# A change to a kernel

A Trainium2 kernel in raw Bass. Each change is traced through the code before it is run; then its result is given, and at the end why.

## The inputs

From the reference program:

~~~python
D_MODEL = 1024
BATCH = 1
SEQ = 1024
DEPTH = 1
GRID_W = 64
CTX_LEN = 256
RET_HEADS = 4
RET_DV = D_MODEL // (2 * RET_HEADS)
RET_DK = RET_DV // 2
HG_HEADS = 4
HG_DV = D_MODEL // (2 * HG_HEADS)
HG_DK = HG_DV
RET_QK_W = RET_HEADS * RET_DK
RET_V_W = RET_HEADS * RET_DV
HG_K_W = HG_HEADS * HG_DK
HG_V_W = HG_HEADS * HG_DV
PROJ_WIDTHS = (RET_QK_W, RET_QK_W, RET_V_W, RET_V_W, HG_K_W, HG_K_W, HG_K_W, HG_V_W, HG_V_W)
PROJ_W = sum(PROJ_WIDTHS)
CHUNK = 64
ROPE_BASE = 10000.0
EPS = 1e-6
N_EXPERTS = 32
TOP_K = 4
D_FF = D_MODEL
SWIGLU_LIMIT = 7.0
SWIGLU_ALPHA = 1.702
MOE_BLOCK = 128
kernel_name = "hybrid_retention_hgrn2_moe_dit"
_drawn_inputs = setup_inputs
def setup_inputs(seed: int = 0) -> dict:
    key = jax.random.key(seed)
    ks = jax.random.split(key, 20)
    f32 = jnp.float32
    sd = D_MODEL ** -0.5
    nrm = lambda k, s: jax.random.normal(k, s, f32)
    return {
        "x": nrm(ks[0], (BATCH, SEQ, D_MODEL)),
        "c": nrm(ks[1], (BATCH, D_MODEL)),
        "ctx": nrm(ks[2], (BATCH, CTX_LEN, D_MODEL)),
        "c_ctx": nrm(ks[3], (D_MODEL,)),
        "w_ada": nrm(ks[4], (DEPTH, D_MODEL, 6 * D_MODEL)) * sd,
        "b_ada": nrm(ks[5], (DEPTH, 6 * D_MODEL)) * 0.02,
        "norm_mix_w": 1.0 + 0.02 * nrm(ks[6], (DEPTH, D_MODEL)),
        "norm_ffn_w": 1.0 + 0.02 * nrm(ks[7], (DEPTH, D_MODEL)),
        "w_in": nrm(ks[8], (DEPTH, D_MODEL, PROJ_W)) * sd,
        "w_out": nrm(ks[9], (DEPTH, D_MODEL, D_MODEL)) * sd,
        "hg_lb": nrm(ks[10], (DEPTH + 1, 2, HG_K_W)) * 0.5,
        "hg_norm_w": 1.0 + 0.02 * nrm(ks[11], (DEPTH, HG_DV)),
        "router_w": nrm(ks[12], (DEPTH, D_MODEL, N_EXPERTS)) * sd,
        "router_b": nrm(ks[13], (DEPTH, N_EXPERTS)) * 0.01,
        "w1": nrm(ks[14], (DEPTH, N_EXPERTS, D_MODEL, 2 * D_FF)) * sd,
        "b1": nrm(ks[15], (DEPTH, N_EXPERTS, 2 * D_FF)) * 0.02,
        "w2": nrm(ks[16], (DEPTH, N_EXPERTS, D_FF, D_MODEL)) * (D_FF ** -0.5),
        "b2": nrm(ks[17], (DEPTH, N_EXPERTS, D_MODEL)) * 0.02,
        "norm_final_w": 1.0 + 0.02 * nrm(ks[18], (D_MODEL,)),
    }
def setup_inputs(seed=0):
    import zlib
    import numpy as np
    out = dict(_drawn_inputs(seed))
    spreads = {}
    factors = {'hg_lb': 2.714,
     'hg_norm_w': 2.982,
     'router_b': 2.855,
     'b1': 6.587,
     'b2': 8.0,
     'norm_final_w': 2.874}
    for name, (base, spread) in spreads.items():
        noise = np.random.default_rng([zlib.crc32(name.encode()), seed]).standard_normal(out[name].shape)
        drawn = base * np.exp(spread * noise) if base else spread * noise
        out[name] = jnp.asarray(drawn.astype(out[name].dtype))
    for name, factor in factors.items():
        out[name] = (out[name] * factor).astype(out[name].dtype)
    return out
~~~

## The kernel

This version passes the check below. Parts that the changes do not touch are left out, as marked.

~~~python
from contextlib import ExitStack
import numpy as np
import concourse.bass as bass
from concourse import mybir
F32 = mybir.dt.float32
F32R = mybir.dt.float32r
U32 = mybir.dt.uint32
I32 = mybir.dt.int32
ALU = mybir.AluOpType
ACT = mybir.ActivationFunctionType
AX = mybir.AxisListType
P = 128
D = 1024
KT = D // P
CTX, SEQ = 256, 1024
CT, LT = CTX // P, SEQ // P
NT = CT + LT
N = CTX + SEQ
HEADS = 4
RDK = 64
HALF = RDK // 2
ADA = 6 * D
NE = 32
TOPK = 4
EPS = 1e-6
# ... lines 26 to 29 left out
SLOTS = 4
WSLOT = 2048
TASKS = NT + LT // 2
# ... lines 33 to 67 left out
def alone(engine, passed):
    engine.sem_inc(passed, 1)
class Steps:
    def __init__(self, engine, sem, base=0):
        self.engine, self.sem, self.base, self.n = engine, sem, base, 0
    def did(self, ins):
        self.n += 1
        ins.then_inc(self.sem, 1)
        return self.n
    def wait(self, n=None):
        self.engine.wait_ge(self.sem, self.base + (self.n if n is None else n))
    def link(self, ins):
        self.did(ins)
        self.wait()
class Machine:
    def __init__(self, nc, ctx):
        self.nc, self.ctx, self.sems = nc, ctx, []
    def sb(self, name, shape, dt=F32):
        return self.ctx.enter_context(self.nc.sbuf_tensor(name, shape, dt))
# ... lines 87 to 90 left out
    def ps(self, name, shape=(P, 512), dt=F32):
        return self.ctx.enter_context(self.nc.psum_tensor(name, list(shape), dt))
    def sem(self, name):
        self.sems.append(self.ctx.enter_context(self.nc.semaphore(name)))
        return self.sems[-1]
# ... lines 96 to 111 left out
        ms = t.sb("ms", [P, NT])
# ... lines 113 to 125 left out
        squared = t.sem("squared")
        ms_ready = t.sem("ms_ready")
        root_ready = t.sem("root_ready")
        normed = t.sem("normed")
        turned = t.sem("turned")
# ... lines 131 to 143 left out
        ident = keep["ident"]
# ... lines 145 to 271 left out
        mm = pe.matmul(out, uT[:, k, tile * P:(tile + 1) * P], w[:, k, cols], start=(k == 0), stop=(k == KT - 1))
    return mm
def hgrn2(nc, m, dram, keep):
    with ExitStack() as ctx:
# ... lines 276 to 278 left out
        NL = len(LEVELS)
# ... lines 280 to 291 left out
        gate = t.sb("h_gate", [P, LT, P])
        sigg = t.sb("h_sigg", [P, LT, P])
        ktok = [t.sb(f"h_ktok{d}", [P, NT, P]) for d in range(2)]
        state = [t.sb(f"h_state{d}", [P, LT + 1, P]) for d in range(2)]
        total = t.sb("h_total", [P, 2, NT])
        st = [t.sb(f"h_st{i}", [P, P]) for i in range(2)]
        o = sigg
        sq = t.sb("h_sq", [P, P])
        ms = t.sb("h_ms", [P, LT])
# ... lines 301 to 307 left out
        ps = [t.ps(f"h_ps{i}") for i in range(4)]
        po = t.ps("h_po")
        tb = [t.ps("h_tb"), po]
# ... lines 311 to 313 left out
        S = {x: t.sem("h_" + x) for x in names}
        slots, landed, released = keep["slots"], keep["landed"], keep["released"]
        staged = [t.sem(f"h_staged{i}") for i in range(2)]
        uT, ident = keep["uT"], keep["ident"]
        W = [slots[i][:].rearrange("p (k n) -> p k n", k=KT) for i in range(4)]
# ... lines 319 to 321 left out
        RNG = [(0, CTX), (CTX, CTX + 512), (CTX + 512, N)]
        FREE_AT = 1 + 3 * NL + 2
        U_FREE = [FREE_AT + 2, FREE_AT + 6]
        STATES_AT = 1 + 3 * NL + 2 * (LT + 1)
# ... lines 326 to 331 left out
        def _(sp):
# ... lines 333 to 337 left out
            with sp.Fori(0, HEADS) as h:
                at = [sp.snap(h * P + x) for x in (O_ZF, O_ZB, O_HQ, O_HV, O_HG)]
                at_r = [sp.snap(h * P + O_RV), sp.snap(h * RDK + O_RQ), sp.snap(h * RDK + O_RK), sp.snap(h * P + O_RG)]
                at_tasks = sp.snap(h * TASKS)
# ... lines 342 to 366 left out
        def _(pe):
            pe.wait_ge(keep["u_ready"], 2 * KT)
            with pe.Fori(0, HEADS) as h:
                def tasks(ns):
                    for n in ns:
# ... lines 372 to 377 left out
                        if n < NT:
                            mm = project(pe, pj[n % 2][:, 0:256], uT, n, W[3], slice(0, 256))
                        else:
                            for i in range(2):
                                mm = project(pe, pj[n % 2][:, i * P:(i + 1) * P], uT, CT + 2 * (n - NT) + i, W[2], slice(P, 2 * P))
# ... lines 383 to 386 left out
                for d in range(2):
                    for j, (a, z) in enumerate(RNG):
# ... lines 389 to 391 left out
                        for k in range(KT):
                            mm = pe.matmul(pj[n % 2][:, 0:z - a], W[0][:, k, d * P:(d + 1) * P], uT[:, k, a:z], start=(k == 0), stop=(k == KT - 1))
                        mm.then_inc(S["z_done"], 1)
                pe.wait_ge(landed[1], h * 32 + (L + 32))
                for j in range(2):
                    pe.wait_ge(S["z_sig"], h * 6 + (5 + j))
                    for k in range(KT):
                        mm = pe.matmul(pj[j][:], W[1][:, k, 0:P], uT[:, k, RNG[j + 1][0]:RNG[j + 1][1]], start=(k == 0), stop=(k == KT - 1))
                    mm.then_inc(S["q_done"], 1)
                for g in range(3):
# ... lines 402 to 405 left out
                    for i in range(min(4, NT - 4 * g)):
                        mm = project(pe, pj[g % 2][:, i * P:(i + 1) * P], uT, 4 * g + i, W[1], slice(P, 2 * P))
                    mm.then_inc(S["v_done"], 1)
                pe.wait_ge(landed[2], h * 16 + (L + 16))
                for g in range(2):
                    pe.wait_ge(S["v_ready"], h * 3 + (g + 2))
                    for i in range(4):
                        mm = project(pe, pj[(g + 1) % 2][:, i * P:(i + 1) * P], uT, CT + 4 * g + i, W[2], slice(0, P))
                    mm.then_inc(S["g_done"], 1)
                tasks(range(0, 2))
                for d in range(2):
                    pe.wait_ge(S["dec_ready"], h * 4 + (d + 1))
                    pe.wait_ge(S["o_ready"], h * LT)
                    for g in range(3):
# ... lines 420 to 424 left out
                        for i in range(min(4, NT - 4 * g)):
                            c = 4 * g + i
                            tt = pe.transpose(tb[n % 2][:, i * P:(i + 1) * P], kdec[d][:, c * P:(c + 1) * P], ident[:])
                        tt.then_inc(S["turned"], 1)
                for d in range(2):
                    for g in range(3):
# ... lines 431 to 436 left out
                        for i in range(min(4, NT - 4 * g)):
                            c = 4 * g + i
                            mm = pe.matmul(ps[bank][:, i * P:(i + 1) * P], ktok[d][:, c, :], val[:, c, :], start=True, stop=True)
# ... lines 440 to 442 left out
                def scores(half, i):
                    j = HT * half + i
                    bank = ps[2 * (j % 2)], ps[2 * (j % 2) + 1]
                    if j >= 2:
                        pe.wait_ge(S["dve"], h * STEPS + PICKED[j - 2])
                    if i == 0:
                        pe.wait_ge(S["lev_ready"], h * 2 + (half + 1))
                    c = slice(i * P, (i + 1) * P)
                    pe.matmul(bank[0][:, 0:P], wk[:, NL, c], q[:, j * P:(j + 1) * P], start=True, stop=True)
                    for l, hl in enumerate(LEVELS[:2]):
                        for a in range(0, P, 2 * hl):
                            for key_at, query_at in ((a, a + hl), (a + hl, a)):
                                pe.matmul(bank[0][key_at:key_at + hl, query_at:query_at + hl], wk[:, l, i * P + key_at:i * P + key_at + hl],
                                          wq[:, l, i * P + query_at:i * P + query_at + hl], start=True, stop=True)
                    for r in range(1, NM):
                        mm = pe.matmul(bank[r // 4][:, (r % 4) * P:(r % 4 + 1) * P], wk[:, r + 1, c], wq[:, r + 1, c], start=True, stop=True)
                    mm.then_inc(S["s_done"], 1)
                def output(j):
# ... lines 461 to 465 left out
                    for d in range(2):
                        mm = pe.matmul(out, qdec[d][:, j * P:(j + 1) * P], state[d][:, j, :], start=False, stop=(d == 1))
# ... lines 468 to 479 left out
        def _(act):
            with act.Fori(0, HEADS) as h:
                at_o = act.snap(h * P + HEADS * P)
# ... lines 483 to 526 left out
                def square(half):
# ... lines 528 to 533 left out
                    act.activation(ms[:, half * HT:(half + 1) * HT], ms[:, half * HT:(half + 1) * HT], ACT.Sqrt).then_inc(S["root_ready"], 1)
                def take(n):
                    act.wait_ge(S["task_done"], h * TASKS + (n + 1))
                    act.wait_ge(staged[n % 2], h * (8 * TASKS) + 16 * (n // 2))
                    act.activation(stage[n % 2][:], pj[n % 2][:, 0:256], ACT.Copy).then_inc(S["task_taken"], 1)
# ... lines 539 to 551 left out
                act.wait_ge(S["o_ready"], h * LT + LT)
                alone(act, S["a_passed"])
                act.dma_start(dram["merged"].rearrange("(i p) n -> p i n", p=P)[:, :, bass.ds(at_o, P)], o[:]).then_inc(S["o_out"], 16)
        @block.gpsimd
        def _(g):
            with g.Fori(0, HEADS) as h:
                c3 = lambda x, a=0, z=N: x[:, a:z].rearrange("p (i n) -> p i n", n=P)
                g.wait_ge(S["cumulated"], h * 2 + 1)
                g.wait_ge(S["u_done"], h * 6)
                g.tensor_tensor(c3(kdec[0]), c3(cum[0])[:, :, P - 1:P].to_broadcast((P, NT, P)), c3(cum[0]), ALU.subtract).then_inc(S["pool_sub"], 1)
# ... lines 562 to 564 left out
                g.tensor_tensor(c3(qdec[1], 0, SEQ), c3(cumb, CTX)[:, :, P - 1:P].to_broadcast((P, LT, P)), c3(cum[1], CTX), ALU.subtract).then_inc(S["pool_sub"], 1)
                for half in range(2):
                    g.wait_ge(S["s_done"], h * LT + half * HT)
                    for l, hl in enumerate(LEVELS):
# ... lines 569 to 571 left out
                        k4, q4 = view(wk[:, l, :]), view(wq[:, l, :])
# ... lines 573 to 578 left out
        def _(v):
            v.wait_ge(keep["lb_ready"], 2)
            c = Steps(v, S["bounds"])
            for n, (src, sign) in enumerate([(keep["lb"], 1.0), (keep["oml"], 1.0), (keep["oml"], -1.0)]):
                v.tensor_scalar(bound[:, :, :, n], src[:].rearrange("p (d h) -> p h d", d=2), sign, None, ALU.mult).then_inc(keep["bound_part"], 1)
            v.wait_ge(keep["bound_part"], 3)
            v.wait_ge(S["const_in"], 48)
            with v.Fori(0, HEADS) as h:
                c = Steps(v, S["dve"], h * STEPS)
                v.wait_ge(S["logf"], h * 2)
                v.tensor_copy(bnd[:], bound[:, bass.ds(h, 1), :, :].rearrange("p a d n -> p (a d) n")).then_inc(S["bounds"], 1)
# ... lines 590 to 599 left out
                for g in range(2):
                    v.wait_ge(S["g_sig"], h * 2 + (g + 1))
                    v.tensor_tensor(gate[:, 4 * g:4 * g + 4, :], pj[(g + 1) % 2][:].rearrange("p (i n) -> p i n", i=4), sigg[:, 4 * g:4 * g + 4, :], ALU.mult).then_inc(S["gate_ready"], 1)
                v.wait_ge(S["gate_ready"], h * 2 + 2)
                c.link(v.tensor_tensor(gate[:], gate[:], nw[:].unsqueeze(1).to_broadcast((P, LT, P)), ALU.mult))
# ... lines 605 to 609 left out
                def levels(half):
                    lo = half * HN
                    v.wait_ge(S["s_done"], h * LT + half * HT)
                    k0, k1 = (key[d][:, CTX + lo:CTX + lo + HN] for d in range(2))
                    c.did(v.tensor_tensor(wk[:, NL, :], k0, k1, ALU.add))
                    for l, hl in enumerate(LEVELS):
# ... lines 616 to 618 left out
                        c.did(v.tensor_tensor(k4[:, :, 0], k4[:, :, 0], view(k0)[:, :, 0], ALU.mult))
                        c.did(v.tensor_tensor(k4[:, :, 1], k4[:, :, 1], view(k1)[:, :, 1], ALU.mult))
                        v.wait_ge(S["lev_exp"], h * (4 * NL) + (half * 2 * NL + 2 * l + 2))
                        x = v.tensor_tensor(wq[:, l, :], wq[:, l, :], q[:, lo:lo + HN], ALU.mult)
                        if l < NL - 1:
                            c.did(x)
                        else:
                            x.then_inc(S["lev_ready"], 1)
                def states():
                    v.wait_ge(S["exped"], h * 6 + 6)
                    v.wait_ge(S["o_done"], h * LT)
                    U = lambda i: ps[i // 4][:, (i % 4) * P:(i % 4 + 1) * P]
                    v.wait_ge(S["u_done"], h * 6 + 3)
                    c.link(v.tensor_copy(state[0][:, LT, :], U(0)))
                    c.link(v.scalar_tensor_tensor(state[0][:, 0, :], state[0][:, LT, :], total[:, 0, 1:2], U(1), ALU.mult, ALU.add))
                    for j in range(LT - 1):
                        c.link(v.scalar_tensor_tensor(state[0][:, j + 1, :], state[0][:, j, :], total[:, 0, CT + j:CT + j + 1], U(CT + j), ALU.mult, ALU.add))
                    v.wait_ge(S["u_done"], h * 6 + 6)
                    U = lambda i: ps[(3 + i // 4) % 4][:, (i % 4) * P:(i % 4 + 1) * P]
                    c.link(v.tensor_copy(state[1][:, LT, :], U(1)))
                    c.link(v.scalar_tensor_tensor(state[1][:, LT - 1, :], state[1][:, LT, :], total[:, 1, 0:1], U(0), ALU.mult, ALU.add))
                    for j in range(LT - 1, 0, -1):
                        c.link(v.scalar_tensor_tensor(state[1][:, j - 1, :], state[1][:, j, :], total[:, 1, CT + j:CT + j + 1], U(CT + j), ALU.mult, ALU.add))
                def pick(j):
                    v.wait_ge(S["s_done"], h * LT + (j + 1))
                    c.did(v.tensor_tensor(picked[:, 0:4, :], ps[2 * (j % 2)][:].rearrange("p (r n) -> p r n", r=4), masks[:, 0:4, :], ALU.mult))
                    c.link(v.tensor_tensor(picked[:, 4:NM, :], ps[2 * (j % 2) + 1][:, 0:(NM - 4) * P].rearrange("p (r n) -> p r n", n=P), masks[:, 4:NM, :], ALU.mult))
                    if j >= 2:
                        v.wait_ge(S["o_done"], h * LT + (j - 1))
                    v.tensor_reduce(st[j % 2][:], picked[:].rearrange("p r n -> p n r"), AX.X, ALU.add).then_inc(S["st_ready"], 1)
                    v.wait_ge(S["st_ready"], h * LT + (j + 1))
                    assert c.n == PICKED[j], (c.n, j)
                def finish(half):
                    sl = slice(half * HT, half * HT + HT)
                    v.wait_ge(S["squared"], h * LT + (half + 1) * HT)
                    v.tensor_scalar(ms[:, sl], ms[:, sl], 1.0 / P, EPS, ALU.mult, ALU.add).then_inc(S["ms_ready"], 1)
                    v.wait_ge(S["root_ready"], h * 2 + (half + 1))
                    c.link(v.reciprocal(ms[:, sl], ms[:, sl]))
                    for j in range(half * HT, half * HT + HT):
                        v.scalar_tensor_tensor(o[:, j, :], po[:, (j % HT) * P:(j % HT + 1) * P], ms[:, j:j + 1], gate[:, j, :], ALU.mult, ALU.mult).then_inc(S["o_ready"], 1)
                levels(0)
                states()
                assert c.n == STATES_AT, c.n
                for j in range(HT):
                    pick(j)
                levels(1)
                pick(HT)
                finish(0)
                for j in range(HT + 1, LT):
                    pick(j)
                finish(1)
                assert c.n == STEPS, c.n
# ... lines 671 to 803 stand in the diff
                c.did(v.tensor_tensor(rot[:, 1], a[:, :, :, 1, :], sb, ALU.mult))
# ... lines 805 to 849 stand in the diff
        g1 = t.sb("o_g1", [P, D])
        scale, shift = t.sb("o_scale", [P, D]), t.sb("o_shift", [P, D])
        fw = t.sb("o_fw", [P, D])
        rw = t.sb("o_rw", [P, KT, NE])
        rb = t.sb("o_rb", [P, NE])
        earlier = t.sb("o_earlier", [P, P])
        tokens = t.sb("o_tokens", [P, LT])
        experts = t.sb("o_experts", [P, NE])
        base = t.sb("o_base", [P, NE])
        ones = t.sb("o_ones", [P, P])
        mt = [t.sb(f"o_mt{j}", [P, D]) for j in range(2)]
        x = [t.sb(f"o_x{j}", [P, D]) for j in range(2)]
        mT = [t.sb(f"o_mT{j}", [P, KT, P]) for j in range(2)]
        h_ = t.sb("o_h", [P, LT, D])
        sq = t.sb("o_sq", [P, D])
        ms = [t.sb(f"o_ms{j}", [P, 1]) for j in range(2)]
        vv = [t.sb(f"o_v{j}", [P, D]) for j in range(2)]
        vT = t.sb("o_vT", [P, KT, P])
        n_parts = t.sb("o_n_parts", [NE, 1])
        lg = t.sb("o_lg", [P, LT, NE])
        top = t.sb("o_top", [P, LT, 8])
        topi = t.sb("o_topi", [P, LT, 8], U32)
        topf = t.sb("o_topf", [P, LT * TOPK])
        ex = t.sb("o_ex", [P, LT, TOPK])
        den = t.sb("o_den", [P, LT])
        pairs = t.sb("o_pairs", [P, LT, TOPK, 2])
        hot = t.sb("o_hot", [P, LT * TOPK, NE])
        pick = t.sb("o_pick", [P, LT * TOPK, NE])
        sel = t.sb("o_sel", [P, LT, NE])
        seen = t.sb("o_seen", [P, LT + 1, NE])
        place = t.sb("o_place", [P, LT, NE])
        dest = t.sb("o_dest", [P, LT * TOPK])
        desti = t.sb("o_desti", [P, LT * TOPK], U32)
        cnt = t.sb("o_cnt", [NE, 2])
        more = t.sb("o_more", [NE, 3, PARTS])
        units = t.sb("o_units", [NE, 4, UNITS])
        mine = t.sb("o_mine", [NE, PARTS, UNITS])
        iota = t.sb("o_iota", [NE, UNITS + 1 + 2 * PARTS])
        tb = [t.ps(f"o_tb{i}") for i in range(2)]
        py = [t.ps(f"o_py{j}", [P, 2, 512]) for j in range(2)]
        pl, pp = t.ps("o_pl"), t.ps("o_pp")
        names = """w_in late_in const_in dve turned mT_ready y_done h_ready squared ms_ready root_ready v_ready
        vT_ready logits_done lg_ready top_ready exped sel_ready placed_done
        sum_out dest_ready scattered seen_ready counted unit_step units_done s_passed""".split()
        S = {n: t.sem("o_" + n) for n in names}
        merged_in, x_in, v_out = ([t.sem(f"o_{n}{j}") for j in range(2)] for n in ("merged_in", "x_in", "v_out"))
        ident = keep["ident"]
        W = [keep["slots"][i][:].rearrange("p (k n) -> p k n", k=KT) for i in range(4)]
# ... lines 898 to 902 left out
        def _(sp):
# ... lines 904 to 907 left out
            for n, dst in enumerate((g1, shift, scale)):
                sp.dma_start(dst[:], dram["ada_rows"][:, n * D:(n + 1) * D].to_broadcast((P, D))).then_inc(S["const_in"], 16)
            sp.dma_start(fw[:], dram["norm_ffn_w"].to_broadcast((P, D))).then_inc(S["const_in"], 16)
            sp.dma_start(rb[:], dram["router_b"].to_broadcast((P, NE))).then_inc(S["const_in"], 16)
# ... lines 912 to 915 left out
            with sp.Fori(0, LT // 2) as t_:
                at = [sp.snap(t_ * (2 * P) + j * P) for j in range(2)]
                for j in range(2):
                    sp.wait_ge(S["turned"], t_ * 8)
                    alone(sp, S["s_passed"])
                    sp.wait_ge(S["h_ready"], t_ * 2)
                    alone(sp, S["s_passed"])
                    sp.dma_start(mt[j][:], dram["merged"][bass.ds(at[j], P), :]).then_inc(merged_in[j], 16)
                    sp.dma_start(x[j][:], dram["x"][0][bass.ds(at[j], P), :]).then_inc(x_in[j], 16)
                for j in range(2):
                    sp.wait_ge(S["v_ready"], t_ * 2 + (j + 1))
                    alone(sp, S["s_passed"])
                    sp.dma_start(dram["v_rows"][bass.ds(at[j], P), :], vv[j][:]).then_inc(v_out[j], 16)
# ... lines 929 to 935 left out
        def _(pe):
            pe.wait_ge(S["w_in"], 16 * 5)
            with pe.Fori(0, LT // 2) as t_:
                for j in range(2):
                    pe.wait_ge(merged_in[j], t_ * 16 + 16)
                    for n in range(2):
# ... lines 942 to 945 left out
                        for k in range(4):
                            tt = pe.transpose(tb[n][:, k * P:(k + 1) * P], mt[j][:, (4 * n + k) * P:(4 * n + k + 1) * P], ident[:])
                        tt.then_inc(S["turned"], 1)
                    pe.wait_ge(S["mT_ready"], t_ * 4 + (2 * j + 2))
                    pe.wait_ge(S["h_ready"], t_ * 2)
                    for c in range(4):
                        for k in range(KT):
                            mm = pe.matmul(py[j][:, c // 2, (c % 2) * 256:(c % 2 + 1) * 256], mT[j][:, k, :], W[c][:, k, :], start=(k == 0), stop=(k == KT - 1))
                    mm.then_inc(S["y_done"], 1)
                for j in range(2):
                    pe.wait_ge(S["v_ready"], t_ * 2 + (j + 1))
                    for n in range(2):
                        if j:
                            pe.wait_ge(S["vT_ready"], t_ * 4 + (n + 1))
                        for k in range(4):
                            tt = pe.transpose(tb[n][:, k * P:(k + 1) * P], vv[j][:, (4 * n + k) * P:(4 * n + k + 1) * P], ident[:])
                        tt.then_inc(S["turned"], 1)
                    pe.wait_ge(S["vT_ready"], t_ * 4 + (2 * j + 2))
                    pe.wait_ge(S["lg_ready"], t_ * 2 + j)
                    for k in range(KT):
                        mm = pe.matmul(pl[:, 0:NE], vT[:, k, :], rw[:, k, :], start=(k == 0), stop=(k == KT - 1))
                    mm.then_inc(S["logits_done"], 1)
# ... lines 968 to 978 left out
        def _(act):
            with act.Fori(0, LT // 2) as t_:
                def root(j):
                    act.wait_ge(S["h_ready"], t_ * 2 + (j + 1))
                    act.wait_ge(S["squared"], t_ * 2 + j)
                    act.activation(sq[:], h_[:, bass.ds(t_ * 2 + j, 1), :].rearrange("p a n -> p (a n)"), ACT.Square, accum_out=ms[j][:]).then_inc(S["squared"], 1)
                    act.wait_ge(S["ms_ready"], t_ * 2 + (j + 1))
                    act.activation(ms[j][:], ms[j][:], ACT.Sqrt).then_inc(S["root_ready"], 1)
                def turned(j, what, to, ready):
# ... lines 988 to 1017 left out
                    v.tensor_scalar(ms[j][:], ms[j][:], 1.0 / D, EPS, ALU.mult, ALU.add).then_inc(S["ms_ready"], 1)
# ... lines 1019 to 1097 left out
def experts(nc, m, dram, keep):
    with ExitStack() as ctx:
        t = Machine(nc, ctx)
        NB = CAP // P
        PIECES, RING, AHEAD = 12, 4, 2
# ... lines 1103 to 1111 left out
        glu, sig = t.sb("e_glu", [P, NB, 512]), t.sb("e_sig", [P, NB, 512])
# ... lines 1113 to 1115 left out
        bias = t.sb("e_bias", [P, 2 * D], F32R)
# ... lines 1117 to 1122 left out
        tb = [t.ps(f"e_tb{i}") for i in range(2)]
# ... lines 1124 to 1126 left out
        S = {n: t.sem("e_" + n) for n in names}
        w_in = [t.sem(f"e_w_in{i}") for i in range(PIECES)]
        gath = [t.sem(f"e_gath{i}") for i in range(NB)]
        ident, U, own = keep["ident"], keep["units"], keep["own"]
# ... lines 1131 to 1148 left out
        def _(sp):
# ... lines 1150 to 1154 left out
            def load(i, e):
                w = (dram["w1"] if i < 8 else dram["w2"])[0][bass.ds(e, 1), :, :].rearrange("a (k p) n -> p (a k) n", p=P)
                if i < 8:
                    col = (i // 2 % 2) * D + (i // 4) * 512
                    w = w[:, i % 2 * KH:(i % 2 + 1) * KH, col:col + 512]
                    to = raw[i][:].rearrange("p (k n) -> p k n", k=KH)
                else:
                    w = w[:, 2 * (i - 8):2 * (i - 8) + 2, :]
                    to = raw[i][:].rearrange("p (k n) -> p k n", k=2)
                sp.dma_start(to, w).then_inc(w_in[i], 16)
# ... lines 1165 to 1232 left out
        def _(pe):
            n_units = units_of(pe)
            def turn(src, at, bank):
                for k in range(4):
                    tt = pe.transpose(tb[bank][:, k * P:(k + 1) * P], src[:, (4 * at + k) * P:(4 * at + k + 1) * P], ident[:])
# ... lines 1238 to 1477 left out
def finish(nc, m, dram, keep):
    with ExitStack() as ctx:
        t = Machine(nc, ctx)
        x = t.sb("f_x", [P, LT, D])
        sq = t.sb("f_sq", [P, D])
        nw = t.sb("f_nw", [P, D])
        ms = t.sb("f_ms", [P, LT])
        w_in, squared, ms_ready, root_ready, inv_ready, ready, out = (t.sem("f_" + n) for n in ("w_in", "squared", "ms_ready", "root_ready", "inv_ready", "ready", "out"))
        x_in = [t.sem(f"f_x_in{i}") for i in range(LT)]
        ctx.callback(t.clear)
        block = ctx.enter_context(nc.Block())
        @block.sync
        def _(sp):
            for i in range(LT):
                sp.dma_start(x[:, i, :], dram["sum"][i * P:(i + 1) * P, :]).then_inc(x_in[i], 16)
            sp.dma_start(nw[:], dram["norm_final_w"].rearrange("(a n) -> a n", a=1).to_broadcast((P, D))).then_inc(w_in, 16)
            for i in range(LT):
                sp.wait_ge(ready, i + 1)
                sp.dma_start(dram["out"][0, i * P:(i + 1) * P, :], x[:, i, :]).then_inc(out, 16)
            sp.wait_ge(out, 16 * LT)
        @block.scalar
        def _(act):
            for i in range(LT):
                act.wait_ge(x_in[i], 16)
                if i:
                    act.wait_ge(squared, i)
                act.activation(sq[:], x[:, i, :], ACT.Square, accum_out=ms[:, i:i + 1]).then_inc(squared, 1)
            for i in range(LT):
                act.wait_ge(ms_ready, i + 1)
                act.activation(ms[:, i:i + 1], ms[:, i:i + 1], ACT.Sqrt).then_inc(root_ready, 1)
        @block.vector
        def _(v):
            v.wait_ge(w_in, 16)
            for i in range(LT):
                r = ms[:, i:i + 1]
                v.wait_ge(squared, i + 1)
                v.tensor_scalar(r, r, 1.0 / D, EPS, ALU.mult, ALU.add).then_inc(ms_ready, 1)
            for i in range(LT):
                r = ms[:, i:i + 1]
                v.wait_ge(root_ready, i + 1)
                v.reciprocal(r, r).then_inc(inv_ready, 1)
                v.wait_ge(inv_ready, i + 1)
                v.scalar_tensor_tensor(x[:, i, :], x[:, i, :], r, nw[:], ALU.mult, ALU.mult).then_inc(ready, 1)
IN = ["x", "c", "ctx", "c_ctx", "w_ada", "b_ada", "norm_mix_w", "norm_ffn_w", "w_in", "w_out", "hg_lb",
      "hg_norm_w", "router_w", "router_b", "w1", "b1", "w2", "b2", "norm_final_w"]
def build(nc, dram, stages=99):
# ... lines 1524 to 1529 left out
        dram["projected"] = nc.dram_tensor("projected", [HEADS * TASKS, P, 256], F32, kind="Internal").ap()
        dram["merged"] = nc.dram_tensor("merged", [SEQ, D], F32, kind="Internal").ap()
# ... lines 1532 to 1535 left out
            ident=m.sb("ident", [P, P]), const_in=m.sem("const_in"),
# ... lines 1537 to 1556 left out
    arrays, dram = {}, {}
# ... lines 1558 to 1566 left out
~~~

## The check

Each version is built for the chip and then run in the instruction-level simulator with its race detector on. The run must end, and the outputs must be finite and agree with the reference within bounds. A version can fail by a data race, a semaphore race, a deadlock, NaN or inf, wrong values, a read of memory that it has not written, or a refusal by the build. The simulator fills memory that was never written with NaN and refuses most reads of bytes that still belong to an earlier tile.

## Change 1, to the kernel above

~~~diff
--- before.py
+++ after.py
@@ -671,133 +671,188 @@
 def retention(nc, m, dram, keep):
     with ExitStack() as ctx:
         t = Machine(nc, ctx)
-        vqk = t.sb("r_vqk", [P, NT, 256])
-        raw_gate = t.sb("r_raw_gate", [P, LT, P])
-        sig = t.sb("r_sig", [P, LT, P])
-        gate = t.sb("r_gate", [P, LT, P])
-        qk = t.sb("r_qk", [P, LT, P])
+        vqk = [t.sb(f"r_vqk{i}", [P, NT, 256]) for i in range(2)]
+        raw_gate = t.sb("r_raw_gate", [P, HEADS, LT, P])
+        sig = t.sb("r_sig", [P, HEADS, LT, P])
+        qk = [t.sb(f"r_qk{i}", [P, LT, P]) for i in range(2)]
         rot = t.sb("r_rot", [P, 4, LT, 2, HALF])
-        kd = t.sb("r_kd", [P, NT, P])
-        qd = t.sb("r_qd", [P, LT, P])
-        qT = t.sb("r_qT", [RDK, LT, P])
-        kT = t.sb("r_kT", [RDK, LT, P])
-        qdT = t.sb("r_qdT", [P, LT, P])
-        state = t.sb("r_state", [P, LT + 1, P])
+        kd = [t.sb(f"r_kd{i}", [P, NT, P]) for i in range(2)]
+        qd = [t.sb(f"r_qd{i}", [P, LT, P]) for i in range(2)]
+        qT = [t.sb(f"r_qT{i}", [RDK, LT, P]) for i in range(2)]
+        kT = [t.sb(f"r_kT{i}", [RDK, LT, P]) for i in range(2)]
+        qdT = [t.sb(f"r_qdT{i}", [P, LT, P]) for i in range(2)]
+        state = [t.sb(f"r_state{i}", [P, LT + 1, P]) for i in range(2)]
         st = t.sb("r_st", [P, LT, P])
-        o = t.sb("r_o", [P, LT, P])
+        o = [t.sb(f"r_o{i}", [P, LT, P]) for i in range(2)]
         sq = t.sb("r_sq", [P, P])
-        ms = t.sb("r_ms", [P, LT])
+        ms = [t.sb(f"r_ms{i}", [P, LT]) for i in range(2)]
+        eps = t.sb("r_eps", [P, 1])
         cos = t.sb("r_cos", [P, LT, HALF])
         sin = t.sb("r_sin", [P, LT, HALF])
-        decay = t.sb("r_decay", [P, P])
-        dcol = t.sb("r_dcol", [P, 5])
+        decay = t.sb("r_decay", [P, HEADS, P])
+        dcol = t.sb("r_dcol", [P, HEADS, 5])
         tb = [t.ps(f"r_tb{i}") for i in range(2)]
         pu = [t.ps(f"r_pu{i}") for i in range(3)]
-        po1 = t.ps("r_po1")
-        po = [pu[2], po1]
-        trig_in = t.sem("r_trig_in")
-        decay_in = t.sem("r_decay_in")
-        s_passed = t.sem("r_s_passed")
-        vqk_in, gate_in = t.sem("r_vqk_in"), t.sem("r_gate_in")
-        g_sig, gate_ready = t.sem("r_g_sig"), t.sem("r_gate_ready")
-        dve = t.sem("r_dve")
-        rotated = t.sem("r_rotated")
-        decayed = t.sem("r_decayed")
-        u_done = t.sem("r_u_done")
-        turned, qT_ready, kT_ready, qdT_ready = t.sem("r_turned"), t.sem("r_qT_ready"), t.sem("r_kT_ready"), t.sem("r_qdT_ready")
-        s_done, st_ready = t.sem("r_s_done"), t.sem("r_st_ready")
-        o_done, squared, ms_ready, root_ready, o_ready, o_out = (t.sem("r_" + x) for x in ("o_done", "squared", "ms_ready", "root_ready", "o_ready", "o_out"))
+        ps = t.ps("r_ps")
+        po = [t.ps(f"r_po{i}") for i in range(2)]
+        names = """trig_in decay_in gate_in g_sig gate_ready eps_set dve rotated kd_ready qd_ready qk_turned qd_turned qT_ready kT_ready qdT_ready
+        u_done states_ready s_done st_ready o_done squared root_ready o_ready""".split()
+        S = {x: t.sem("r_" + x) for x in names}
+        vqk_in = [t.sem(f"r_vqk_in{i}") for i in range(2)]
+        o_out = [t.sem(f"r_o_out{i}") for i in range(2)]
         ident = keep["ident"]
-        STATES_AT = 10 + 4 + 2 * (LT - 1)
-        DVE_STEPS = STATES_AT + 1
         ctx.callback(t.clear)
         block = ctx.enter_context(nc.Block())
         @block.sync
         def _(sp):
-            sp.dma_start(cos[:].rearrange("p a b -> p (a b)"), dram["cos"]).then_inc(trig_in, 16)
-            sp.dma_start(sin[:].rearrange("p a b -> p (a b)"), dram["sin"]).then_inc(trig_in, 16)
-            with sp.Fori(0, HEADS) as h:
-                at_o, at_tasks = sp.snap(h * P), sp.snap(h * TASKS)
-                sp.wait_ge(o_done, h * 2)
-                alone(sp, s_passed)
-                sp.dma_start(vqk[:], dram["projected"][bass.ds(at_tasks, NT), :, :].rearrange("n p c -> p n c")).then_inc(vqk_in, 16)
-                sp.wait_ge(gate_ready, h * 2)
-                alone(sp, s_passed)
-                sp.dma_start(raw_gate[:].rearrange("p (n i) c -> p n (i c)", i=2), dram["projected"][bass.ds(at_tasks + NT, LT // 2), :, :].rearrange("n p c -> p n c")).then_inc(gate_in, 16)
-                sp.wait_ge(st_ready, h * 2)
-                alone(sp, s_passed)
-                sp.dma_start(decay[:], dram["retdecay"][bass.ds(h, 1), :, :].rearrange("a s t -> (a s) t")).then_inc(decay_in, 16)
-                sp.dma_start(dcol[:], dram["retcols"][bass.ds(h, 1), :, :].rearrange("a s t -> (a s) t")).then_inc(decay_in, 16)
-                sp.wait_ge(o_ready, h * LT + LT)
-                alone(sp, s_passed)
-                sp.dma_start(dram["merged"].rearrange("(i p) n -> p i n", p=P)[:, :, bass.ds(at_o, P)], o[:]).then_inc(o_out, 16)
-            sp.wait_ge(o_out, 16 * HEADS)
+            def load(h):
+                if h >= 2:
+                    sp.wait_ge(S["o_done"], 2 * (h - 1))
+                    sp.wait_ge(S["kd_ready"], h - 1)
+                sp.dma_start(vqk[h % 2][:], dram["projected"][h * TASKS:h * TASKS + NT, :, :].rearrange("n p c -> p n c")).then_inc(vqk_in[h % 2], 16)
+            load(0)
+            sp.dma_start(cos[:].rearrange("p a b -> p (a b)"), dram["cos"]).then_inc(S["trig_in"], 16)
+            sp.dma_start(sin[:].rearrange("p a b -> p (a b)"), dram["sin"]).then_inc(S["trig_in"], 16)
+            sp.dma_start(dcol[:], dram["retcols"].rearrange("a s t -> s a t")).then_inc(S["decay_in"], 16)
+            sp.dma_start(decay[:], dram["retdecay"].rearrange("a s t -> s a t")).then_inc(S["decay_in"], 16)
+            load(1)
+            for h in range(HEADS):
+                sp.dma_start(raw_gate[:, h].rearrange("p (n i) c -> p n (i c)", i=2), dram["projected"][h * TASKS + NT:(h + 1) * TASKS, :, :].rearrange("n p c -> p n c")).then_inc(S["gate_in"], 16)
+            for h in range(HEADS):
+                if h + 2 < HEADS:
+                    load(h + 2)
+                sp.wait_ge(S["o_ready"], h * LT + LT)
+                sp.dma_start(dram["merged"].rearrange("(i p) n -> p i n", p=P)[:, :, h * P:(h + 1) * P], o[h % 2][:]).then_inc(o_out[h % 2], 16)
+            for i in range(2):
+                sp.wait_ge(o_out[i], 16 * HEADS // 2)
         @block.tensor
         def _(pe):
-            with pe.Fori(0, HEADS) as h:
-                for n in range(4):
-                    src = qk if n < 2 else qd
-                    pe.wait_ge(rotated if n < 2 else decayed, h + 1)
-                    if n == 2:
-                        pe.wait_ge(qT_ready, h * 2 + 1)
-                        pe.wait_ge(kT_ready, h * 2 + 1)
-                    if n == 3:
-                        pe.wait_ge(qT_ready, h * 2 + 2)
-                        pe.wait_ge(kT_ready, h * 2 + 2)
+            def turn_qk(h):
+                pe.wait_ge(S["rotated"], h + 1)
+                pe.wait_ge(S["qdT_ready"], 2 * h)
+                for g in range(2):
                     for i in range(4):
-                        tt = pe.transpose(tb[n % 2][:, i * P:(i + 1) * P], src[:, 4 * (n % 2) + i, :], ident[:])
-                    tt.then_inc(turned, 1)
-                pe.wait_ge(decayed, h + 1)
-                pe.wait_ge(vqk_in, h * 16 + 16)
-                pe.wait_ge(o_ready, h * LT)
+                        tt = pe.transpose(tb[g][:, i * P:(i + 1) * P], qk[h % 2][:, 4 * g + i, :], ident[:])
+                    tt.then_inc(S["qk_turned"], 1)
+            def turn_qd(h):
+                pe.wait_ge(S["qd_ready"], h + 1)
+                for g in range(2):
+                    pe.wait_ge(S["qT_ready"], 2 * h + g + 1)
+                    pe.wait_ge(S["kT_ready"], 2 * h + g + 1)
+                    for i in range(4):
+                        tt = pe.transpose(tb[g][:, i * P:(i + 1) * P], qd[h % 2][:, 4 * g + i, :], ident[:])
+                    tt.then_inc(S["qd_turned"], 1)
+            def updates(h):
+                pe.wait_ge(S["kd_ready"], h + 1)
+                pe.wait_ge(vqk_in[h % 2], 16 * (h // 2 + 1))
+                if h:
+                    pe.wait_ge(S["states_ready"], h)
                 for g in range(3):
                     for i in range(4 if g < 2 else 2):
-                        mm = pe.matmul(pu[g][:, i * P:(i + 1) * P], kd[:, 4 * g + i, :], vqk[:, 4 * g + i, 0:P], start=True, stop=True)
-                    mm.then_inc(u_done, 1)
-                pe.wait_ge(dve, h * DVE_STEPS + STATES_AT)
+                        mm = pe.matmul(pu[g][:, i * P:(i + 1) * P], kd[h % 2][:, 4 * g + i, :], vqk[h % 2][:, 4 * g + i, 0:P], start=True, stop=True)
+                    mm.then_inc(S["u_done"], 1)
+            def scores(h, g):
+                pe.wait_ge(S["qT_ready"], 2 * h + g + 1)
+                pe.wait_ge(S["kT_ready"], 2 * h + g + 1)
+                if h or g:
+                    pe.wait_ge(S["st_ready"], 2 * h + g)
+                for i in range(4):
+                    mm = pe.matmul(ps[:, i * P:(i + 1) * P], kT[h % 2][:, 4 * g + i, :], qT[h % 2][:, 4 * g + i, :], start=True, stop=True)
+                mm.then_inc(S["s_done"], 1)
+            def outputs(h):
+                pe.wait_ge(S["states_ready"], h + 1)
                 for g in range(2):
-                    pe.wait_ge(qT_ready, h * 2 + (g + 1))
-                    pe.wait_ge(kT_ready, h * 2 + (g + 1))
-                    for i in range(4):
-                        mm = pe.matmul(pu[g][:, i * P:(i + 1) * P], kT[:, 4 * g + i, :], qT[:, 4 * g + i, :], start=True, stop=True)
-                    mm.then_inc(s_done, 1)
-                for g in range(2):
-                    pe.wait_ge(qdT_ready, h * 2 + (g + 1))
-                    pe.wait_ge(st_ready, h * 2 + (g + 1))
+                    pe.wait_ge(S["qdT_ready"], 2 * h + g + 1)
+                    pe.wait_ge(S["st_ready"], 2 * h + g + 1)
+                    if h:
+                        pe.wait_ge(S["o_ready"], (h - 1) * LT + 4 * g + 4)
                     for i in range(4):
                         j = 4 * g + i
-                        pe.matmul(po[g][:, i * P:(i + 1) * P], st[:, j, :], vqk[:, CT + j, 0:P], start=True, stop=False)
-                        mm = pe.matmul(po[g][:, i * P:(i + 1) * P], qdT[:, j, :], state[:, j, :], start=False, stop=True)
-                    mm.then_inc(o_done, 1)
+                        pe.matmul(po[g][:, i * P:(i + 1) * P], qdT[h % 2][:, j, :], state[h % 2][:, j, :], start=True, stop=False)
+                        mm = pe.matmul(po[g][:, i * P:(i + 1) * P], st[:, j, :], vqk[h % 2][:, CT + j, 0:P], start=False, stop=True)
+                    mm.then_inc(S["o_done"], 1)
+            turn_qk(0)
+            scores(0, 0)
+            turn_qd(0)
+            updates(0)
+            for h in range(HEADS):
+                last = h == HEADS - 1
+                if not last:
+                    turn_qk(h + 1)
+                scores(h, 1)
+                if not last:
+                    turn_qd(h + 1)
+                outputs(h)
+                if not last:
+                    scores(h + 1, 0)
+                    updates(h + 1)
         @block.scalar
         def _(act):
-            with act.Fori(0, HEADS) as h:
-                act.wait_ge(gate_in, h * 16 + 16)
-                act.wait_ge(gate_ready, h * 2)
-                act.activation(sig[:], raw_gate[:], ACT.Sigmoid).then_inc(g_sig, 1)
+            def decayed(h):
+                act.wait_ge(S["rotated"], h + 1)
+                if h >= 2:
+                    act.wait_ge(S["u_done"], 3 * (h - 1))
+                    act.wait_ge(S["qd_turned"], 2 * (h - 1))
+                d = lambda n: dcol[:, h, n:n + 1]
+                for b in range(2):
+                    x = act.activation(qd[h % 2][:, :, b * RDK:(b + 1) * RDK], qk[h % 2][:, :, 0:RDK], ACT.Copy, scale=d(b))
+                x.then_inc(S["qd_ready"], 1)
+                for b in range(2):
+                    act.activation(kd[h % 2][:, 0:CT, b * RDK:(b + 1) * RDK], vqk[h % 2][:, 0:CT, 192:256], ACT.Copy, scale=d(2 + b))
+                    x = act.activation(kd[h % 2][:, CT:, b * RDK:(b + 1) * RDK], qk[h % 2][:, :, RDK:], ACT.Copy, scale=d(2 + b))
+                x.then_inc(S["kd_ready"], 1)
+            def turned_qk(h):
                 for g in range(2):
-                    act.wait_ge(turned, h * 4 + (g + 1))
-                    act.activation(qT[:, 4 * g:4 * g + 4, :], tb[g][0:RDK, :].rearrange("p (i n) -> p i n", i=4), ACT.Copy).then_inc(qT_ready, 1)
+                    act.wait_ge(S["qk_turned"], 2 * h + g + 1)
+                    if h >= 2:
+                        act.wait_ge(S["s_done"], 2 * (h - 1))
+                    act.activation(qT[h % 2][:, 4 * g:4 * g + 4, :], tb[g][0:RDK, :].rearrange("p (i n) -> p i n", i=4), ACT.Copy).then_inc(S["qT_ready"], 1)
+                    act.activation(kT[h % 2][:, 4 * g:4 * g + 4, :], tb[g][RDK:, :].rearrange("p (i n) -> p i n", i=4), ACT.Copy).then_inc(S["kT_ready"], 1)
+            def turned_qd(h):
                 for g in range(2):
-                    act.wait_ge(turned, h * 4 + (g + 3))
-                    act.activation(qdT[:, 4 * g:4 * g + 4, :], tb[g][:].rearrange("p (i n) -> p i n", i=4), ACT.Copy).then_inc(qdT_ready, 1)
+                    act.wait_ge(S["qd_turned"], 2 * h + g + 1)
+                    if h >= 2:
+                        act.wait_ge(S["o_done"], 2 * (h - 1))
+                    act.activation(qdT[h % 2][:, 4 * g:4 * g + 4, :], tb[g][:].rearrange("p (i n) -> p i n", i=4), ACT.Copy).then_inc(S["qdT_ready"], 1)
+            def roots(h):
                 for g in range(2):
-                    act.wait_ge(o_done, h * 2 + (g + 1))
+                    act.wait_ge(S["o_done"], 2 * h + g + 1)
+                    if h >= 2:
+                        act.wait_ge(S["o_ready"], (h - 1) * LT)
                     for i in range(4):
                         j = 4 * g + i
-                        if j:
-                            act.wait_ge(squared, h * LT + j)
-                        act.activation(sq[:], po[g][:, i * P:(i + 1) * P], ACT.Square, accum_out=ms[:, j:j + 1]).then_inc(squared, 1)
-                act.wait_ge(ms_ready, h + 1)
-                act.activation(ms[:], ms[:], ACT.Sqrt).then_inc(root_ready, 1)
+                        if h or j:
+                            act.wait_ge(S["squared"], h * LT + j)
+                        act.activation(sq[:], po[g][:, i * P:(i + 1) * P], ACT.Square, accum_out=ms[h % 2][:, j:j + 1]).then_inc(S["squared"], 1)
+                act.wait_ge(S["squared"], h * LT + LT)
+                act.activation(ms[h % 2][:], ms[h % 2][:], ACT.Sqrt, scale=1.0 / P, bias=eps[:]).then_inc(S["root_ready"], 1)
+            act.wait_ge(S["decay_in"], 32)
+            for h in range(HEADS):
+                act.wait_ge(S["gate_in"], 16 * HEADS)
+                act.activation(sig[:, h], raw_gate[:, h], ACT.Sigmoid).then_inc(S["g_sig"], 1)
+            act.wait_ge(S["eps_set"], 1)
+            decayed(0)
+            turned_qk(0)
+            turned_qd(0)
+            for h in range(HEADS):
+                if h:
+                    roots(h - 1)
+                if h + 1 < HEADS:
+                    decayed(h + 1)
+                    turned_qk(h + 1)
+                    turned_qd(h + 1)
+            roots(HEADS - 1)
         @block.vector
         def _(v):
-            v.wait_ge(trig_in, 32)
-            with v.Fori(0, HEADS) as h:
-                c = Steps(v, dve, h * DVE_STEPS)
-                v.wait_ge(vqk_in, h * 16 + 16)
-                a = vqk[:, CT:NT, P:].rearrange("p i (q f d) -> p i q f d", q=2, f=2)
-                q4 = qk[:].rearrange("p i (q f d) -> p i q f d", q=2, f=2)
+            c = Steps(v, S["dve"])
+            def rotate(h):
+                v.wait_ge(vqk_in[h % 2], 16 * (h // 2 + 1))
+                if h >= 2:
+                    v.wait_ge(S["qk_turned"], 2 * (h - 1))
+                    v.wait_ge(S["kd_ready"], h - 1)
+                    v.wait_ge(S["qd_ready"], h - 1)
+                a = vqk[h % 2][:, CT:NT, P:].rearrange("p i (q f d) -> p i q f d", q=2, f=2)
+                q4 = qk[h % 2][:].rearrange("p i (q f d) -> p i q f d", q=2, f=2)
                 cb = cos[:].unsqueeze(2).to_broadcast((P, LT, 2, HALF))
                 sb = sin[:].unsqueeze(2).to_broadcast((P, LT, 2, HALF))
                 c.did(v.tensor_tensor(rot[:, 0], a[:, :, :, 0, :], cb, ALU.mult))
@@ -805,45 +860,59 @@
                 c.did(v.tensor_tensor(rot[:, 2], a[:, :, :, 0, :], sb, ALU.mult))
                 c.link(v.tensor_tensor(rot[:, 3], a[:, :, :, 1, :], cb, ALU.mult))
                 c.did(v.tensor_tensor(q4[:, :, :, 0, :], rot[:, 0], rot[:, 1], ALU.subtract))
-                v.tensor_tensor(q4[:, :, :, 1, :], rot[:, 2], rot[:, 3], ALU.add).then_inc(rotated, 1)
-                v.wait_ge(rotated, h + 1)
                 c.wait()
-                v.wait_ge(decay_in, h * 32 + 32)
-                for b in range(2):
-                    c.did(v.tensor_scalar(kd[:, 0:CT, b * RDK:(b + 1) * RDK], vqk[:, 0:CT, 192:256], dcol[:, 2 + b:3 + b], None, ALU.mult))
-                    c.did(v.tensor_scalar(kd[:, CT:, b * RDK:(b + 1) * RDK], qk[:, :, RDK:], dcol[:, 2 + b:3 + b], None, ALU.mult))
-                    if b == 0:
-                        c.did(v.tensor_scalar(qd[:, :, 0:RDK], qk[:, :, 0:RDK], dcol[:, 0:1], None, ALU.mult))
-                v.tensor_scalar(qd[:, :, RDK:], qk[:, :, 0:RDK], dcol[:, 1:2], None, ALU.mult).then_inc(decayed, 1)
-                for g in range(2):
-                    v.wait_ge(turned, h * 4 + (g + 1))
-                    v.tensor_copy(kT[:, 4 * g:4 * g + 4, :], tb[g][RDK:, :].rearrange("p (i n) -> p i n", i=4)).then_inc(kT_ready, 1)
-                v.wait_ge(g_sig, h + 1)
-                v.tensor_tensor(gate[:], raw_gate[:], sig[:], ALU.mult).then_inc(gate_ready, 2)
-                v.wait_ge(u_done, h * 3 + 3)
+                v.tensor_tensor(q4[:, :, :, 1, :], rot[:, 2], rot[:, 3], ALU.add).then_inc(S["rotated"], 1)
+                v.wait_ge(S["rotated"], h + 1)
+            def gate(h):
+                v.wait_ge(S["g_sig"], h + 1)
+                v.tensor_tensor(sig[:, h], raw_gate[:, h], sig[:, h], ALU.mult).then_inc(S["gate_ready"], 1)
+            def states(h):
+                s_ = state[h % 2]
+                v.wait_ge(S["u_done"], h * 3 + 3)
+                if h >= 2:
+                    v.wait_ge(S["o_done"], 2 * (h - 1))
                 U = lambda b, i: pu[i // 4][b * RDK:(b + 1) * RDK, (i % 4) * P:(i % 4 + 1) * P]
-                S = lambda b, j: state[b * RDK:(b + 1) * RDK, j, :]
-                g0, g1 = dcol[0:RDK, 4:5], dcol[RDK:, 4:5]
-                c.did(v.tensor_copy(S(0, LT), U(0, 0)))
-                c.link(v.tensor_copy(S(1, LT), U(1, 1)))
-                c.did(v.scalar_tensor_tensor(S(0, 0), S(0, LT), g0, U(0, 1), ALU.mult, ALU.add))
-                c.link(v.scalar_tensor_tensor(S(1, LT - 1), S(1, LT), g1, U(1, 0), ALU.mult, ALU.add))
+                X = lambda b, j: s_[b * RDK:(b + 1) * RDK, j, :]
+                g0, g1 = dcol[0:RDK, h, 4:5], dcol[RDK:, h, 4:5]
+                c.did(v.tensor_copy(X(0, LT), U(0, 0)))
+                c.link(v.tensor_copy(X(1, LT), U(1, 1)))
+                c.did(v.scalar_tensor_tensor(X(0, 0), X(0, LT), g0, U(0, 1), ALU.mult, ALU.add))
+                c.link(v.scalar_tensor_tensor(X(1, LT - 1), X(1, LT), g1, U(1, 0), ALU.mult, ALU.add))
                 for j in range(LT - 1):
                     n = LT - 1 - j
-                    c.did(v.scalar_tensor_tensor(S(0, j + 1), S(0, j), g0, U(0, CT + j), ALU.mult, ALU.add))
-                    c.link(v.scalar_tensor_tensor(S(1, n - 1), S(1, n), g1, U(1, CT + n), ALU.mult, ALU.add))
-                assert c.n == STATES_AT
-                for g in range(2):
-                    v.wait_ge(s_done, h * 2 + (g + 1))
-                    v.tensor_tensor(st[:, 4 * g:4 * g + 4, :], pu[g][:].rearrange("p (i n) -> p i n", i=4), decay[:].unsqueeze(1).to_broadcast((P, 4, P)), ALU.mult).then_inc(st_ready, 1)
-                v.wait_ge(squared, h * LT + LT)
-                v.tensor_scalar(ms[:], ms[:], 1.0 / P, EPS, ALU.mult, ALU.add).then_inc(ms_ready, 1)
-                v.wait_ge(root_ready, h + 1)
-                c.link(v.reciprocal(ms[:], ms[:]))
-                v.wait_ge(o_out, h * 16)
+                    c.did(v.scalar_tensor_tensor(X(0, j + 1), X(0, j), g0, U(0, CT + j), ALU.mult, ALU.add))
+                    x = v.scalar_tensor_tensor(X(1, n - 1), X(1, n), g1, U(1, CT + n), ALU.mult, ALU.add)
+                    c.link(x)
+                v.sem_inc(S["states_ready"], 1)
+            def masked(h, g):
+                v.wait_ge(S["s_done"], 2 * h + g + 1)
+                if h:
+                    v.wait_ge(S["o_done"], 2 * (h - 1) + g + 1)
+                v.tensor_tensor(st[:, 4 * g:4 * g + 4, :], ps[:].rearrange("p (i n) -> p i n", i=4), decay[:, h].unsqueeze(1).to_broadcast((P, 4, P)), ALU.mult).then_inc(S["st_ready"], 1)
+            def finish(h):
+                v.wait_ge(S["root_ready"], h + 1)
+                if h >= 2:
+                    v.wait_ge(o_out[h % 2], 16 * (h // 2))
+                c.link(v.reciprocal(ms[h % 2][:], ms[h % 2][:]))
+                v.wait_ge(S["gate_ready"], h + 1)
                 for j in range(LT):
-                    v.scalar_tensor_tensor(o[:, j, :], po[j // 4][:, (j % 4) * P:(j % 4 + 1) * P], ms[:, j:j + 1], gate[:, j, :], ALU.mult, ALU.mult).then_inc(o_ready, 1)
-                assert c.n == DVE_STEPS
+                    v.scalar_tensor_tensor(o[h % 2][:, j, :], po[j // 4][:, (j % 4) * P:(j % 4 + 1) * P], ms[h % 2][:, j:j + 1], sig[:, h, j, :], ALU.mult, ALU.mult).then_inc(S["o_ready"], 1)
+            v.memset(eps[:], EPS).then_inc(S["eps_set"], 1)
+            v.wait_ge(S["trig_in"], 32)
+            v.wait_ge(S["decay_in"], 32)
+            rotate(0)
+            gate(0)
+            for h in range(HEADS):
+                if h + 1 < HEADS:
+                    rotate(h + 1)
+                if h:
+                    finish(h - 1)
+                masked(h, 0)
+                states(h)
+                masked(h, 1)
+                if h + 1 < HEADS:
+                    gate(h + 1)
+            finish(HEADS - 1)
 def route(nc, m, dram, keep):
     with ExitStack() as ctx:
         t = Machine(nc, ctx)
~~~

### Trace

1. The hunks in order.
- SBUF: `vqk`, `qk`, `kd`, `qd`, `qT`, `kT`, `qdT`, `state`, `o`, `ms` become pairs. `raw_gate`, `sig`, `decay`, `dcol` hold all heads. `gate` goes and `eps` arrives.
- PSUM: `tb` 2, `pu` 3, `ps` 1, `po` 2.
- Semaphores: a dictionary `S`, plus `vqk_in[2]` and `o_out[2]`.
- SP: unrolled loads and stores.
- PE: five helpers in a skewed order.
- ACT: takes over the decay scaling and the `kT` copy; the root folds in `eps`.
- DVE: `rotate`, `gate`, `states`, `masked`, `finish`, also skewed.

2. PSUM and names. The banks are 2+3+1+2 = 8, exactly the eight banks. The `hgrn2` part has four `ps`, `po`, `h_tb` and the `pj` pair, so it already fills eight, and no persistent bank is hidden beneath it. Every `S[...]` key used is in `names`, `states_ready` and `eps_set` included.

3. SBUF bytes per partition: `vqk` 20480, `raw_gate` and `sig` 32768, `qk` 8192, `rot` 8192, `kd` 10240, `qd`, `qT`, `kT` and `qdT` 32768, `state` 9216, `st` 4096, `o` 8192, `sq`, `ms` and `eps` about 600, `cos` and `sin` 2048, `decay` 2048, `dcol` 80. The sum is about 138900. Four weight slots of 2048 words add 32768 if 4-byte, giving about 171700 against roughly 212992 usable. If `uT` (8·1280·4 = 40960) were still allocated, the sum with `ident` would pass the limit by a few hundred bytes. The lines that allocate `uT` and set its lifetime are left out. `retention` does not read it, and the total cannot be formed; this stays a residual risk.

4. Loads. Can `load(2)` overwrite `vqk[0]` too early? It waits `o_done >= 2` and `kd_ready >= 1`. Readers of head 0 are `rotate(0)`, `decayed(0)`, `updates(0)` and `outputs(0)`. PE completes matmuls in program order, so `o_done` 2 covers both PE readers. `kd_ready` 1 covers ACT, which waited for `rotated` 1, raised by the last DVE op after a `c.wait()` covering both input readings. `load(3)` waits 4 and 2, matching head 1. Closed.

5. DMA semaphores. `vqk_in[0]` goes 16 then 32. The wait for 16 in `rotate(0)` and `updates(0)` is passed before `load(2)` is issued, so no mixed count arises. `gate_in` collects four DMAs, but its only wait is 64, the full total. `trig_in` and `decay_in` are waited only at 32, also full. `o_out[0]` is waited at 16 in `finish(2)`; its second store waits `o_ready >= 24`, after that wait. The final wait is 16·4//2 = 32 each. These respect the Trainium skill's DMA page, which says only the full increment means data landed.

6. DVE rotation. Four products end in `c.link`, so `rot` is complete. Then come `q4[...0]`, `c.wait()`, and `q4[...1]` with `rotated`. The next `rotate` writes `rot` after `v.wait_ge(S["rotated"], h + 1)`. For h=2, `qk[0]` is released by `qk_turned >= 2`, `kd_ready >= 1` and `qd_ready >= 1`: PE and both ACT reading groups. For h=3 the values are 4, 2, 2. Closed.

7. ACT decay. `decayed(0)` follows `decay_in >= 32` and `rotated >= 1`. The context part of `kd` comes from `vqk[:, 0:CT, 192:256]`, landed by the wait DVE made before `rotated`. Only the last of two `qd` and four `kd` writes increments. ScalarE's queue is strict FIFO; the Trainium skill warns of same-engine read-after-write, but no ACT instruction here reads `qd` or `kd`, and the parts are disjoint. The replaced code also let PE read `kd` on an increment from a later `qd` write. For h=2, `u_done >= 3` and `qd_turned >= 2` free the old buffers. Copy takes a `[P,1]` fp32 scale; the ScalarE page allows a per-partition scale pointer, and plain copy runs there.

8. Transposes. `turn_qk(h)` waits `qdT_ready >= 2h` before reusing `tb`; `turn_qd` waits `qT_ready` and `kT_ready` at 2h+g+1 for each bank. ACT reads bank g only after `qk_turned` or `qd_turned` 2h+g+1. The `kT` copy reads PSUM partitions 64–127 and writes 64 partitions from 0, as the old DVE copy did; ScalarE may read PSUM. For h=2, `s_done >= 2` releases `qT[0]` and `kT[0]`, and `o_done >= 2` releases `qdT[0]`. The banks never meet two engines.

9. Scores. `ps` is written for (h,g) only after `st_ready >= 2h+g`, and read after `s_done >= 2h+g+1`. `masked(1,0)` rewrites half 0 of `st` after `o_done >= 1`; `masked(3,1)` waits 6. Both free exactly the previous head's half.

10. States. `updates(1)` writes `pu` after `states_ready >= 1`. Could the bare `v.sem_inc` fire before the last state write? The PSUM page warns that a sequencer increment is not completion. Here the final `c.link(x)` waits for the full DVE count, including its `did` partner, before `sem_inc`. Slots 0..7 and LT are written in both halves before use. For h=2, `state[0]` waits `o_done >= 2`. Closed by that link.

11. Outputs. Each column group runs its `qdT`·`state` matmul with start, then `st`·`vqk` with stop. The next start clears only bits, and the earlier group is already complete. `outputs(1)` waits `o_ready` 4 and 8 for its banks. Those follow `finish(0)`, which follows `root_ready` 1, so ACT's squares of `po` are also over.

12. Roots. Each Square waits for the earlier `squared` count before reusing `sq`; Sqrt waits (h+1)·8, so the accumulator is complete. `eps` is fenced by `eps_set`. Sqrt(sum/128 + EPS) equals the old pair. `roots(2)` waits `o_ready >= 8` before overwriting `ms[0]`. The reciprocal is linked before its use, and `gate_ready >= h+1` fences the in-place `sig`.

13. Deadlock walk. PE: qk0, s00, qd0, u0, qk1, s01, qd1, out0, s10, u1. DVE: rot0, gate0, rot1, masked00, states0, masked01, gate1, rot2. ACT reaches `turned_qd(1)` without needing `out0`. `out0` needs `st_ready` 2 and `states_ready` 1, both given before rot2, so `load(2)` lands and rot2 runs. ACT `roots(0)` then feeds `finish(0)`; s10 and u1 feed masked10 and states1; qk2 has `rotated` 3 and `qdT_ready` 4, so s11 runs. `roots(0)` precedes `decayed(2)`, whose waits are 3 and 2, so out1 proceeds. SP needs `o_ready` 8, then `load(3)` waits `o_done` 4; rot3 waits only on it, and finish0 is already past. At the end, `finish(2)` needs `o_out[0]` 16, issued long before, and `roots(3)` needs `o_ready` 16. No cycle.

14. Shapes: `projected[h*14+10:(h+1)*14]` is four rows, matching LT//2. `retcols` and `retdecay` rearranged to `s a t` match `[P,4,5]` and `[P,4,P]`. `merged` columns h·128 are disjoint.

15. No printed access is left unordered and no wait unsatisfied. The riskiest new access is PE rewriting `pu` on a bare increment, closed by `c.link(x)` before `v.sem_inc`. The remaining doubt is the unseen lifetime of `uT` against SBUF space. The forecast is a pass.

Verdict before the run: it passes the check (chance of passing: 82 in 100).

### Result

The version passed the check. It also gave the right result on a Trainium2 chip.

## Why change 1 passed

A near version failed with a semaphore race:

~~~text
SemaphoreRace: DVE (I-3147) waits for semaphore $204 r_o_out >= 32, which can be met by SP (I-2438) (incremented it to 32) and also by SP (I-2440) (incremented it to 48): on hardware the wait may pass after either.
~~~

From that version to this one:

~~~diff
--- before.py
+++ after.py
@@ -697,7 +697,8 @@
         po = [t.ps(f"r_po{i}") for i in range(2)]
         names = """trig_in decay_in gate_in g_sig gate_ready eps_set dve rotated kd_ready qd_ready qk_turned qd_turned qT_ready kT_ready qdT_ready
-        u_done states_ready s_done st_ready o_done squared root_ready o_ready o_out""".split()
+        u_done states_ready s_done st_ready o_done squared root_ready o_ready""".split()
         S = {x: t.sem("r_" + x) for x in names}
         vqk_in = [t.sem(f"r_vqk_in{i}") for i in range(2)]
+        o_out = [t.sem(f"r_o_out{i}") for i in range(2)]
         ident = keep["ident"]
         ctx.callback(t.clear)
@@ -722,6 +723,7 @@
                     load(h + 2)
                 sp.wait_ge(S["o_ready"], h * LT + LT)
-                sp.dma_start(dram["merged"].rearrange("(i p) n -> p i n", p=P)[:, :, h * P:(h + 1) * P], o[h % 2][:]).then_inc(S["o_out"], 16)
-            sp.wait_ge(S["o_out"], 16 * HEADS)
+                sp.dma_start(dram["merged"].rearrange("(i p) n -> p i n", p=P)[:, :, h * P:(h + 1) * P], o[h % 2][:]).then_inc(o_out[h % 2], 16)
+            for i in range(2):
+                sp.wait_ge(o_out[i], 16 * HEADS // 2)
         @block.tensor
         def _(pe):
@@ -891,5 +893,5 @@
                 v.wait_ge(S["root_ready"], h + 1)
                 if h >= 2:
-                    v.wait_ge(S["o_out"], 16 * (h - 1))
+                    v.wait_ge(o_out[h % 2], 16 * (h // 2))
                 c.link(v.reciprocal(ms[h % 2][:], ms[h % 2][:]))
                 v.wait_ge(S["gate_ready"], h + 1)
~~~

The fragile place is the reuse of `o[h % 2]`. `finish(h)` must know that the store of head h-2 has landed, and by then the store of head h-1 can already be in flight.

With one shared `o_out`, `finish(3)` waited `16 * (h - 1)` = 32. The stores of heads 0, 1 and 2 raise the count to 16, 32 and 48. The store of head 2 needs only `o_ready` >= 24, which `finish(2)` supplies before `finish(3)` waits. The message says the wait for 32 can be met by SP I-2438 (to 32) and I-2440 (to 48). By their counts these are the second and third stores, those of heads 1 and 2.

The rule comes from the message, and the Trainium skill's DMA page agrees: engines finish independently, so with two DMAs in flight on one semaphore, one can fill the other's count. It asks for one semaphore per in-flight slot.

Here `.then_inc(o_out[h % 2], 16)` and `v.wait_ge(o_out[h % 2], 16 * (h // 2))` provide that. `finish(2)` waits `o_out[0]` >= 16, set only by head 0's store, since head 2's store needs `o_ready` 24. `finish(3)` waits `o_out[1]` >= 16, set only by head 1's store, since head 3's store needs `o_ready` 32, produced after that wait.

The trace in hindsight. The forecast was right. Step 5 decided the real risk, but traced only `o_out[0]`; the reported race was at 32, which is the wait now made on `o_out[1]`. Step 15 ranked `pu` as riskiest instead.

False steps:
- Step 3, "by a few hundred bytes": 138900 + 32768 + 40960 + 512 = 213140, which is about 150 above the step's own rough figure of 212992.
- Step 4, "both input readings": `rotate` reads `vqk` in four products.
- Step 13, "rot3 waits only on it": `rotate(3)` also waits `qk_turned` 4, `kd_ready` 2 and `qd_ready` 2. "whose waits are 3 and 2": `decayed(2)` also waits `rotated` 3.

Step 3 rested on left-out lines about `uT`; the result settles that the kernel fits. Step 2 took the unprinted `pj` allocation as two banks.

To carry over. When a change double-buffers a tile that DMAs store from, check, for each wait that frees a buffer, whether the next buffer's store can already be in flight on the same semaphore without being ordered after the increments that the wait counts; if so, order it after them, or give each buffer its own semaphore, with the wait recounted per buffer.
